# A change to a kernel

A Trainium2 kernel in raw Bass. Each change is traced through the code before it is run; then its result is given, and at the end why.

## The inputs

From the reference program:

~~~python
D_MODEL = 1024
BATCH = 1
SEQ = 1024
DEPTH = 1
DEC_BATCH = 8
DEC_SEQ = 4
PAST_LEN = 1024
PAGE_SIZE = 128
NSA_HEADS = 8
NSA_KV_HEADS = 2
NSA_GROUP = NSA_HEADS // NSA_KV_HEADS
HEAD_DIM = 64
NSA_WIDTH = NSA_HEADS * HEAD_DIM
NSA_KV_WIDTH = NSA_KV_HEADS * HEAD_DIM
CMP_BLOCK = 32
CMP_STRIDE = 16
CMP_HIDDEN = 64
SEL_BLOCK = 64
N_SEL = 16
WINDOW = 512
Q_BLOCK = 128
GDN_HEADS = 8
GDN_DK = 64
GDN_DV = 64
GDN_QK_WIDTH = GDN_HEADS * GDN_DK
GDN_WIDTH = GDN_HEADS * GDN_DV
CONV_W = 4
CONV_DIM = 2 * GDN_QK_WIDTH + GDN_WIDTH
GDN_CHUNK = 64
IN_SIZES = (NSA_WIDTH, 6 * NSA_KV_WIDTH, 3 * NSA_HEADS, NSA_WIDTH, CONV_DIM, GDN_HEADS, GDN_HEADS, GDN_WIDTH, 2 * D_MODEL)
IN_WIDTH = NSA_WIDTH + 6 * NSA_KV_WIDTH + 3 * NSA_HEADS + NSA_WIDTH + CONV_DIM + 2 * GDN_HEADS + GDN_WIDTH + 2 * D_MODEL
EPS = 1e-6
kernel_name = 'hybrid_nsa_gdn_step'
~~~

The reference program's inputs, by name, type and shape:

~~~text
x_prompt: float32 [1, 1024, 1024]
x_sample: float32 [8, 4, 1024]
cache_cmp_kv: float32 [1, 80, 128, 2, 2, 64]
cache_sel_kv: float32 [1, 80, 128, 2, 2, 64]
cache_win_kv: float32 [1, 8, 512, 2, 2, 64]
state_conv: float32 [1, 8, 3, 1536]
state_gdn: float32 [1, 8, 8, 64, 64]
page_table: int32 [8, 8]
c_prompt: float32 [1, 1024]
c_sample: float32 [8, 1024]
norm_g: float32 [1, 1024]
w_ada: float32 [1, 1024, 3072]
b_ada: float32 [1, 3072]
w_in: float32 [1, 1024, 5928]
cmp_pe_k: float32 [1, 32, 64]
cmp_w1_k: float32 [1, 32, 64, 64]
cmp_w2_k: float32 [1, 64, 64]
cmp_pe_v: float32 [1, 32, 64]
cmp_w1_v: float32 [1, 32, 64, 64]
cmp_w2_v: float32 [1, 64, 64]
conv_w: float32 [1, 4, 1536]
conv_b: float32 [1, 1536]
gdn_a_log: float32 [1, 8]
gdn_dt_bias: float32 [1, 8]
gdn_norm_g: float32 [1, 64]
w_o_nsa: float32 [1, 512, 1024]
w_o_gdn: float32 [1, 512, 1024]
w_out: float32 [1, 1024, 1024]
final_g: float32 [1024]
~~~

## The kernel

This version passes the check below. Parts that the changes do not touch are left out, as marked.

~~~python
from contextlib import ExitStack
import numpy as np
import concourse.bass as bass
from concourse import mybir
F32 = mybir.dt.float32
I32 = mybir.dt.int32
ALU = mybir.AluOpType
ACT = mybir.ActivationFunctionType
AX = mybir.AxisListType.X
P = 128
D_MODEL = 1024
SEQ = 1024
# ... lines 13 to 15 left out
KT = D_MODEL // P
TB = TOK // 3
QT = SEQ // P
H, HD = 8, 64
# ... lines 20 to 36 left out
def stage_input(nc, T):
    with ExitStack() as ctx:
        sb = lambda n, s, d=F32: ctx.enter_context(nc.sbuf_tensor(n, s, d))
# ... lines 40 to 51 left out
        adaP = ctx.enter_context(nc.psum_tensor("adaP", [P, 2, 512], F32))
        sumP = ctx.enter_context(nc.psum_tensor("sumP", [P, 3, 512], F32))
        trP = ctx.enter_context(nc.psum_tensor("trP", [P, 512], F32))
# ... lines 55 to 60 left out
        hT, gate, ones, ident = T["hT"], T["gate"], T["ones"], T["ident"]
        ada_rows = [ada[:, n, :] for n in range(4)] + [gate[:, n, :] for n in range(2)]
        by_sample = lambda k: hT[:, k, SEQ:TOK].rearrange("p (b t) -> p b t", b=NB)
        with nc.Block() as block:
            @block.sync
            def _(sp):
# ... lines 67 to 69 left out
                sp.dma_start(ident[:], T["in"]["ident"]).then_inc(ld_b, 16)
# ... lines 71 to 98 left out
            def _(pe):
# ... lines 100 to 107 left out
                for n in range(6):
                    if n == 4:
                        pe.wait_ge(ada_ready, 4)
                        pe.wait_ge(ld_b, 48)
                        for i in range(4):
                            mm = pe.transpose(trP[:, i * P:(i + 1) * P], ada[:, i, :], ident[:])
# ... lines 114 to 163 left out
def load_pairs(eng, T, pair, half, pages):
    for p in pages:
        page = eng.value_load(T["pages"][0:1, bass.ds(pair * (2 * NPAGE) + p, 1)], min_val=0, max_val=NPOOL - 1)
        eng.dma_start(T["xc"][half][:, p], T["in"]["cmp_pool"][bass.ds(page, 1)].rearrange("a p (k s n) -> (a p) k s n", k=2, s=16)).then_inc(T["ld_x"][half], 16)
def load_pages(eng, T, G, first, count, dst, pool, loaded):
    with eng.Fori(first, first + count) as i:
        page = eng.value_load(T["pages"][0:1, bass.ds(i + G * SG * NPAGE, 1)], min_val=0, max_val=NPOOL - 1)
        eng.dma_start(dst[:].rearrange("p b n t -> p (b n) t")[:, bass.ds(i, 1), :], pool[bass.ds(page, 1)].rearrange("a p t -> p a t")).then_inc(loaded, 16)
def stage_nsa_project(nc, T):
    with ExitStack() as ctx:
        sb = lambda n, s, d=F32: ctx.enter_context(nc.sbuf_tensor(n, s, d))
        sem = lambda n: ctx.enter_context(nc.semaphore(n))
        w = [sb(f"w{i}", [P, KT, 256]) for i in range(2)]
        wt, ld_wt, ld_pg = T["wt"], T["ld_wt"], T["ld_pg"]
        featP = [ctx.enter_context(nc.psum_tensor(f"featP{i}", [P, 3, 512], F32)) for i in range(2)]
        tokP = ctx.enter_context(nc.psum_tensor("tokP", [P, 2, 512], F32))
# ... lines 180 to 186 left out
        with nc.Block() as block:
            @block.sync
            def _(sp):
                for n, (blk, _, _, _, _) in enumerate(dests):
                    if n == 2:
# ... lines 192 to 195 left out
                        for half in range(2):
                            load_pairs(sp, T, half, half, range(2 * NPAGE))
# ... lines 198 to 201 left out
            def _(pe):
                pe.wait_ge(ld_wt, 32)
                for n, (t, h) in enumerate(tiles):
# ... lines 205 to 220 left out
            def _(dve):
                for n, (t, h) in enumerate(tiles):
# ... lines 223 to 231 left out
            def _(act):
                act.wait_ge(ld_pg, 32)
                for n, (_, dst, at, fn, scale) in enumerate(dests):
# ... lines 235 to 245 left out
def stage_compress(nc, T):
    with ExitStack() as ctx:
        sb = lambda n, s, d=F32: ctx.enter_context(nc.sbuf_tensor(n, s, d))
        sem = lambda n: ctx.enter_context(nc.semaphore(n))
# ... lines 250 to 254 left out
        trP = ctx.enter_context(nc.psum_tensor("trP2", [P, 2, 512], F32))
        preP = ctx.enter_context(nc.psum_tensor("preP", [P, 2, 512], F32))
        kvP = ctx.enter_context(nc.psum_tensor("kvP", [P, 2, 512], F32))
# ... lines 258 to 261 left out
        kvt, kvT, kcT, vc, ident = T["kvt"], T["kvT"], T["kcT"], T["vc"], T["ident"]
        BLK = [0, 1, 2, 4]
        with nc.Block() as block:
            @block.sync
            def _(sp):
# ... lines 267 to 272 left out
                for half in range(2):
                    sp.wait_ge(pre_prod, half + 2)
                    load_pairs(sp, T, 2 + half, half, range(NPAGE))
            @block.tensor
            def _(pe):
                for t in range(QT + 1):
# ... lines 279 to 281 left out
                    for n, c in list(enumerate(BLK))[0 if t < QT else 2:]:
                        mm = pe.transpose(trP[:, t % 2, n * P:n * P + m], kvt[0:m, t, c * P:(c + 1) * P], ident[0:m, 0:m])
# ... lines 284 to 303 left out
                with pe.Fori(0, NB // 4) as i:
                    for half in range(2):
                        pe.wait_ge(ld_x[half], i * (32 * NPAGE) + 32 * NPAGE)
                        conv(lambda kv, t: xc[half][:, :, kv, t, :], 1 - half, 128).then_inc(pre_prod, 1)
                    pe.wait_ge(cmp_ready, i * 2 + 1)
                    for half in range(2):
                        pe.wait_ge(hs_ready, i * 2 + half + 2)
                        up(1 - half, 2).then_inc(cmp_prod, 1)
# ... lines 312 to 333 left out
            def _(dve):
# ... lines 335 to 344 left out
                with dve.Fori(0, NB // 4) as i:
                    for half in range(2):
                        dve.wait_ge(cmp_prod, i * 2 + half + 2)
                        b, p_ = i * 4 + 2 * half, kvP[:, 1 - half]
                        dve.tensor_copy(kcT[:, bass.ds(b, 2), 0:NCMP], p_[:, 0:128].rearrange("p (a n) -> p a n", a=2)[:, :, 0:NCMP])
                        dve.tensor_copy(vc[:, bass.ds(b, 2), :], p_[0:NCMP, 128:384].rearrange("p (a n) -> p a n", a=2)).then_inc(cmp_ready, 1)
def stage_sample_attention(nc, T):
# ... lines 352 to 354 left out
    with ExitStack() as ctx:
        sb = lambda n, s, d=F32: ctx.enter_context(nc.sbuf_tensor(n, s, d))
        sem = lambda n: ctx.enter_context(nc.semaphore(n))
# ... lines 358 to 364 left out
        pT = sb("pT", [P, 15, P])
# ... lines 366 to 372 left out
        scoreP = ctx.enter_context(nc.psum_tensor("scoreP", [P, 4, 512], F32))
        ptP = ctx.enter_context(nc.psum_tensor("ptP", [P, 2, 512], F32))
        oP = ctx.enter_context(nc.psum_tensor("oP", [P, 512], F32))
        miscP = ctx.enter_context(nc.psum_tensor("miscP", [P, 512], F32))
# ... lines 377 to 381 left out
        ident, kvt, kvT, kcT, vc, zaT = T["ident"], T["kvt"], T["kvT"], T["kcT"], T["vc"], T["zaT"]
# ... lines 383 to 386 left out
        with nc.Block() as block:
# ... lines 388 to 401 left out
            def _(po):
                po.memset(qs[:], 0.0).then_inc(qs_zero, 1)
                po.wait_ge(qs_zero, 1)
                for g in range(2):
                    r = slice(g * HD, (g + 1) * HD)
# ... lines 407 to 416 left out
            def _(pe):
# ... lines 418 to 420 left out
                for G in range(NG):
# ... lines 422 to 433 left out
                    for n in range(3):
                        for b in range(SG):
                            keys = kW[:, b, :] if n == 2 else kS[:, b, 4 * n:4 * n + 4, :].rearrange("p n t -> p (n t)")
                            mm = pe.matmul(scoreP[32 * b:32 * b + 32, 1 + n, :], lhs(b), keys)
                    mm.then_inc(sel_s, 1)
                    pe.wait_ge(v, VG * G + 3)
                    pe.transpose(ptP[0:NCMP, 0, 0:P], sc[:, C:C + NCMP], ident[:]).then_inc(pt_ready, 1)
                    pe.wait_ge(pt_out, 5 * G + 1)
                    for b in range(SG):
                        pe.matmul(oP[32 * b:32 * b + 32, 0:P], pT[0:NCMP, 0, 32 * b:32 * b + 32], vc[:, G * SG + b, :])
                    pe.matmul(miscP[:, 32:48], pT[0:NCMP, 0, :], tab[0:NCMP, c_map:c_map + 16]).then_inc(imp_p, 1)
# ... lines 445 to 447 left out
                    for grp in range(2):
                        for n in range(4):
                            mm = pe.transpose(ptP[:, 1 - grp, n * P:(n + 1) * P], sc[:, S0 + (4 * grp + n) * P:S0 + (4 * grp + n + 1) * P], ident[:])
# ... lines 451 to 453 left out
                    for n in range(4):
                        mm = pe.transpose(ptP[:, 1, n * P:(n + 1) * P], sc[:, W0 + n * P:W0 + (n + 1) * P], ident[:])
                    mm.then_inc(pt_ready, 1)
                    pe.wait_ge(pt_out, 5 * G + 3)
                    pe.transpose(ptP[0:NS, 0, 0:P], sc[:, S1:S1 + NS], ident[:])
                    pe.transpose(ptP[0:NS, 0, P:2 * P], sc[:, W1:W1 + NS], ident[:]).then_inc(pt_ready, 1)
# ... lines 460 to 464 left out
                    quads = [slice(32 * b, 32 * b + 32) for b in range(SG)]
                    for n in range(8):
                        for b, c in enumerate(quads):
                            pe.matmul(oP[c, P:2 * P], pT[:, 1 + n, c], vS[:, b, n, :], start=(n == 0), stop=False, skip_group_check=True)
                    for c in quads:
                        pe.matmul(oP[c, P:2 * P], pT[0:NS, 9, c], kvt[0:NS, QT, 3 * P:4 * P], start=False, stop=True, skip_group_check=True)
                    for n in range(4):
                        for b, c in enumerate(quads):
                            pe.matmul(oP[c, 2 * P:3 * P], pT[:, 10 + n, c], vW[:, b, n, :], start=(n == 0), stop=False, skip_group_check=True)
                    for c in quads:
                        mm = pe.matmul(oP[c, 2 * P:3 * P], pT[0:NS, 14, c], kvt[0:NS, QT, 5 * P:6 * P], start=False, stop=True, skip_group_check=True)
                    mm.then_inc(o_done, 1)
                    pe.wait_ge(v, VG * G + 17)
                    pe.transpose(miscP[:, P:2 * P], oz[:].rearrange("p g d -> p (g d)"), ident[:]).then_inc(o_done, 1)
                    pe.wait_ge(v, VG * G + 18)
            @block.scalar
            def _(act):
                act.activation(gts[:], kvt[0:NS, QT, 6 * P:6 * P + 24], ACT.Sigmoid).then_inc(gate_sig, 1)
                for G in range(NG):
# ... lines 484 to 489 left out
                    for k, (m, dst, src) in enumerate([
                            (P, pT[:, 1:5, :], ptP[:, 1, :].rearrange("p (n t) -> p n t", n=4)),
                            (P, pT[:, 5:9, :], ptP[:, 0, :].rearrange("p (n t) -> p n t", n=4)),
                            (P, pT[:, 10:14, :], ptP[:, 1, :].rearrange("p (n t) -> p n t", n=4)),
                            (NS, pT[0:NS, 9:15:5, :], ptP[0:NS, 0, 0:2 * P].rearrange("p (n t) -> p n t", n=2))]):
# ... lines 495 to 497 left out
            def _(dve):
# ... lines 499 to 505 left out
                for G in range(NG):
                    n_v = [VG * G]
                    def done(ins):
                        ins.then_inc(v, 1)
                        n_v[0] += 1
                    def settle():
                        dve.wait_ge(v, n_v[0])
                    dve.wait_ge(cmp_s, G + 1)
                    dve.wait_ge(gate_row, G + 1)
                    link(dve.tensor_tensor(sc[:, C:C + NCMP], scoreP[:, 0, 0:NCMP], tab[:, c_cmp:c_cmp + NCMP], ALU.add))
                    done(dve.tensor_reduce(sm[:, 0:1], sc[:, C:C + NCMP], AX, ALU.max, negate=True))
                    link(dve.tensor_tensor(g3[:], miscP[:, 0:24].rearrange("p (h c) -> p c h", c=3), tab[:, c_hm:c_hm + H].unsqueeze(1).to_broadcast([P, 3, H]), ALU.mult))
                    link(dve.tensor_reduce(sm[:, 10:13], g3[:], AX, ALU.add))
                    dve.wait_ge(e, 3 * G + 1)
                    done(dve.reciprocal(sm[:, 6:7], sm[:, 1:2]))
                    settle()
                    link(dve.tensor_scalar(sc[:, C:C + NCMP], sc[:, C:C + NCMP], sm[:, 6:7], None, ALU.mult))
                    done(dve.scalar_tensor_tensor(sc[:, C:C + NCMP], sc[:, C:C + NCMP], TINY, sc[:, C:C + NCMP], ALU.is_ge, ALU.mult))
                    dve.wait_ge(pt_ready, 5 * G + 1)
                    dve.tensor_copy(pT[0:NCMP, 0, :], ptP[0:NCMP, 0, 0:P]).then_inc(pt_out, 1)
                    dve.wait_ge(imp_p, 2 * G + 1)
                    done(dve.tensor_copy(imp_r[:], miscP[:, 32:48]))
                    dve.wait_ge(imp_p, 2 * G + 2)
                    imp = miscP[:, 65:79]
                    link(dve.tensor_reduce(sm[:, 7:8], imp, AX, ALU.min))
                    link(dve.scalar_tensor_tensor(drop[:, 0, 0:14], imp, sm[:, 7:8], tab[:, c_io + 1:c_io + 15], ALU.is_equal, ALU.mult))
                    link(dve.tensor_reduce(sm[:, 8:9], drop[:, 0, 0:14], AX, ALU.max))
                    link(dve.tensor_scalar(drop[:, 1, :], tab[:, c_io:c_io + 16], sm[:, 8:9], NEG, ALU.is_equal, ALU.mult))
                    dve.wait_ge(sel_s, G + 1)
                    link(dve.tensor_tensor(sc[:, S0:S1].rearrange("p (b n) -> p b n", b=2), scoreP[:, 1:3, :], tab[:, c_sel:c_sel + NK].rearrange("p (b n) -> p b n", b=2), ALU.add), wait=False)
                    link(dve.tensor_tensor(sc[:, S1:W0], scoreP[:, 0, 64:96], tab[:, c_new + 32 * G:c_new + 32 * G + 32], ALU.add))
                    s3 = sc[:, S0:S1].rearrange("p (b n) -> p b n", b=16)
                    link(dve.tensor_tensor(s3, s3, drop[:, 1, :].unsqueeze(2).to_broadcast([P, 16, 64]), ALU.add))
                    done(dve.tensor_reduce(sm[:, 2:3], sc[:, S0:W0], AX, ALU.max, negate=True))
                    link(dve.tensor_tensor(sc[:, W0:W1], scoreP[:, 3, :], tab[:, c_win:c_win + WIN], ALU.add), wait=False)
                    link(dve.tensor_tensor(sc[:, W1:END], scoreP[:, 0, 96:128], tab[:, c_new + 32 * G:c_new + 32 * G + 32], ALU.add))
                    done(dve.tensor_reduce(sm[:, 4:5], sc[:, W0:END], AX, ALU.max, negate=True))
                    dve.wait_ge(e, 3 * G + 3)
                    done(dve.reciprocal(sm[:, 13:14], sm[:, 3:4]))
                    done(dve.reciprocal(sm[:, 14:15], sm[:, 5:6]))
                    settle()
                    done(dve.tensor_tensor(sm[:, 11:13], sm[:, 11:13], sm[:, 13:15], ALU.mult))
                    settle()
                    done(dve.tensor_scalar(sm[:, 16:19], sm[:, 10:13], tab[:, c_m:c_m + 1], None, ALU.mult))
                    done(dve.tensor_scalar(sm[:, 19:22], sm[:, 10:13], tab[:, c_m + 1:c_m + 2], None, ALU.mult))
                    settle()
                    dve.wait_ge(o_done, 2 * G + 1)
                    for c in range(3):
                        for g in range(2):
                            src, k = oP[:, c * P + g * HD:c * P + (g + 1) * HD], sm[:, 16 + 3 * g + c:17 + 3 * g + c]
                            if c == 0:
                                done(dve.tensor_scalar(oz[:, g, :], src, k, None, ALU.mult))
                            else:
                                done(dve.scalar_tensor_tensor(oz[:, g, :], src, k, oz[:, g, :], ALU.mult, ALU.add))
                        if c < 2:
                            settle()
                    dve.wait_ge(o_done, 2 * G + 2)
                    ot = miscP[:, P:2 * P].rearrange("p (b g j t) -> p g b j t", b=SG, g=2, j=NJ)
                    link(dve.tensor_copy(half_o[:], ot[:, 0]))
                    link(dve.tensor_tensor(half_o[:], half_o[:], ot[:, 1], ALU.add))
                    zs = zaT[:, :, SEQ + G * SG * NT:SEQ + (G + 1) * SG * NT].rearrange("p j (b t) -> p b j t", b=SG)
                    done(dve.tensor_tensor(zs, zs, half_o[:], ALU.mult))
                    assert n_v[0] == VG * (G + 1)
                    settle()
def stage_prompt_attention(nc, T):
    W_MAX = WIN + P
    PAIRS = QT * NJ
    U = 2 * PAIRS
    RING = 3
    head_slope = lambda g, j: 0.5 ** (g * NJ + j + 1)
    def at(u):
        return u // 2 // NJ, u // 2 % NJ, u % 2
    def width(u):
        i, _, kind = at(u)
        return min((i + 1) * P, W_MAX) if kind else (i + 1) * P
    compressed = lambda i: 8 * i + 7
    def blocks(u):
        i, _, kind = at(u)
        n = width(u) // P
        keys = [(kind, c * P, P, i + 1 - n + c) for c in range(n)]
        return keys + ([(2, W_MAX, compressed(i), None)] if kind else [])
    groups = [[blocks(u)[n:n + 2] for n in range(0, len(blocks(u)), 2)] for u in range(U)]
    base = [sum(len(g) for g in groups[:u]) for u in range(U + 1)]
# ... lines 589 to 611 stand in the diff
        pt_ready, pt_act, pt_dve, pv_done, z_done = sem("ppt_ready"), sem("ppt_act"), sem("ppt_dve"), sem("pv_done"), sem("z_done")
        kvt, kvT, kcT, vc, qT, zaT, ident = T["kvt"], T["kvT"], T["kcT"], T["vc"], T["qT"], T["zaT"], T["ident"]
        half = [slice(0, HD), slice(HD, P)]
        def copied(eng, k):
            if owner[k]:
                eng.wait_ge(pt_act, by_act[k + 1])
            else:
                eng.wait_ge(pt_dve, by_dve[k + 1])
        def copy_out(eng, u, k, done, write):
# ... lines 621 to 634 stand in the diff
            def _(sp):
                load_pages(sp, T, 0, 0, SG * NPAGE, T["kS"], T["in"]["sel_k"], T["ld_k"])
                load_pages(sp, T, 0, 0, SG * NPAGE, T["vS"], T["in"]["sel_v"], T["ld_v"])
                o, sel = T["out"], lambda c: slice(c * 2 * P, (c + 1) * 2 * P)
                rows = lambda ap: ap.rearrange("a b t k g d -> (a b t) (k g d)")
                sp.dma_start(rows(o["cmp_p"]).rearrange("(n p) c -> p n c", p=P), kvt[:, 0:QT, sel(0)]).then_inc(st_kv, 16)
                sp.dma_start(rows(o["sel_p"]).rearrange("(n p) c -> p n c", p=P), kvt[:, 0:QT, sel(1)]).then_inc(st_kv, 16)
                sp.dma_start(rows(o["win_p"]).rearrange("(n p) c -> p n c", p=P), kvt[:, QT // 2:QT, sel(2)]).then_inc(st_kv, 16)
                sp.dma_start(rows(o["cmp_s"]), kvt[0:NS, QT, sel(0)]).then_inc(st_kv, 16)
                sp.dma_start(rows(o["sel_s"]), kvt[0:NS, QT, sel(1)]).then_inc(st_kv, 16)
                win = o["win_s"].rearrange("a b t k g d -> (a b) t (k g d)")
                for b in range(NB):
                    sp.dma_start(win[b, WIN - NT:WIN, :], kvt[b * NT:(b + 1) * NT, QT, sel(2)]).then_inc(st_kv, 16)
                sp.dma_start(win[:, 0:WIN - NT, :], T["in"]["cache_win"][:, NT:WIN, :]).then_inc(st_kv, 16)
                sp.wait_ge(st_kv, 16 * (6 + NB))
            @block.tensor
            def _(pe):
                def scores(u):
                    i, j, kind = at(u)
                    n = width(u)
                    k0 = (i + 1) * P - n
                    q = lambda g: qT[half[g], j, i * P:(i + 1) * P]
                    if u:
                        pe.wait_ge(biased, 2 * u)
                    last = [None, None]
                    for c in range(0, n, 512):
                        m = min(512, n - c)
                        for g in range(2):
                            last[g] = pe.matmul(sP[g][:, c // 512, 0:m], q(g), kvT[half[g], kind, k0 + c:k0 + c + m])
                    if kind:
                        for g in range(2):
                            last[g] = pe.matmul(sP[g][:, 1, P:P + compressed(i)], q(g), kcT[half[g], NB, 0:compressed(i)])
                    for g in range(2):
                        last[g].then_inc(score_prod[g], 1)
# ... lines 669 to 679 stand in the diff
                    copied(pe, k)
                    if k == base[2 * p] and p >= 2:
                        pe.wait_ge(z_done, p - 1)
                    grp = groups[u][k - base[u]]
# ... lines 684 to 703 stand in the diff
                    i, j, kind = at(u)
                    act.wait_ge(biased, 2 * u + g + 1)
                    x = ss[:, u % RING, g, 0:width(u)]
                    e = act.activation(x, x, ACT.Exp, bias=low[:, u % 4, g, 0:1], scale=-1.0, accum_out=sums[:, u % 4, g, 0:1])
                    if kind:
                        x = ss[:, u % RING, g, W_MAX:W_MAX + compressed(i)]
                        e = act.activation(x, x, ACT.Exp, bias=low[:, u % 4, g, 1:2], scale=-1.0, accum_out=sums[:, u % 4, g, 1:2])
                    e.then_inc(exped, 1)
                exps(0, 0)
                exps(0, 1)
                exps(1, 0)
                for u in range(U):
                    if u + 1 < U:
                        exps(u + 1, 1)
                    for k in range(base[u], base[u + 1]):
                        if owner[k]:
                            copy_out(act, u, k, pt_act, lambda dst, src: act.activation(dst, src, ACT.Copy))
                    if u + 2 < U:
                        exps(u + 2, 0)
            @block.vector
            def _(dve):
                dve.wait_ge(T["ld_d"], 64)
                def bias(u, g):
                    i, j, kind = at(u)
                    n = width(u)
                    table = dist_w[:, W_MAX - n:] if kind and n == W_MAX else dist[:, SEQ - n:]
                    dve.wait_ge(score_prod[g], u + 1)
                    if u >= RING:
                        dve.wait_ge(pt_ready, base[u - RING + 1])
                    flat = sP[g][:].rearrange("p a b -> p (a b)")
                    x = dve.tensor_tensor_reduce(out=ss[:, u % RING, g, 0:n], in0=flat[:, 0:n], in1=table, scale=-head_slope(g, j), scalar=GUARD,
                                                 op0=ALU.add, op1=ALU.min, accum_out=low[:, u % 4, g, 0:1])
                    if kind:
                        c = slice(W_MAX, W_MAX + compressed(i))
                        x = dve.tensor_tensor_reduce(out=ss[:, u % RING, g, c], in0=flat[:, c], in1=dist_c[:, i, 0:compressed(i)], scale=-head_slope(g, j), scalar=GUARD,
                                                     op0=ALU.add, op1=ALU.min, accum_out=low[:, u % 4, g, 1:2])
                    x.then_inc(biased, 1)
                def invert(u, g):
                    i, j, kind = at(u)
                    dve.wait_ge(exped, 2 * u + g + 1)
                    s = sums[:, u % 4, g, 0:1 + kind]
                    if kind and i == 0:
                        dve.tensor_scalar(s, s, 1e-30, None, ALU.max).then_inc(floored, 1)
                        dve.wait_ge(floored, u + g)
                    dve.reciprocal(inv[:, u % 4, g, 0:1 + kind], s).then_inc(inverted, 1)
# ... lines 749 to 755 stand in the diff
                bias(1, 0)
                invert(0, 1)
                bias(1, 1)
                invert(1, 0)
                for u in range(U):
                    if u + 1 < U:
                        invert(u + 1, 1)
                    if u + 2 < U:
                        bias(u + 2, 0)
                        bias(u + 2, 1)
                    if u % 2 == 0 and u:
                        gate_output(u // 2 - 1)
                    mine = [k for k in range(base[u], base[u + 1]) if not owner[k]]
                    for k in mine[:1]:
                        copy_out(dve, u, k, pt_dve, dve.tensor_copy)
                    if u + 2 < U:
                        invert(u + 2, 0)
                    for k in mine[1:]:
                        copy_out(dve, u, k, pt_dve, dve.tensor_copy)
                gate_output(PAIRS - 1)
            @block.gpsimd
            def _(po):
                def weigh(u, g):
                    i, j, kind = at(u)
                    gate = lambda c: gates[:, i, 3 * (g * NJ + j) + c:3 * (g * NJ + j) + c + 1]
                    po.wait_ge(inverted, 2 * u + g + 1)
                    x = ss[:, u % RING, g, 0:width(u)]
                    po.tensor_scalar(x, x, inv[:, u % 4, g, 0:1], gate(1 + kind), ALU.mult, ALU.mult).then_inc(scaled, 1)
                def weigh_compressed(u, g):
                    i, j, kind = at(u)
                    x = ss[:, u % RING, g, W_MAX:W_MAX + compressed(i)]
                    gate = gates[:, i, 3 * (g * NJ + j):3 * (g * NJ + j) + 1]
                    po.tensor_scalar(x, x, inv[:, u % 4, g, 1:2], gate, ALU.mult, ALU.mult).then_inc(scaled, 1)
                for u in range(U):
                    for g in range(2):
                        weigh(u, g)
                    if u % 2:
                        for g in range(2):
                            weigh_compressed(u, g)
def stage_gdn_project(nc, T):
    with ExitStack() as ctx:
        sb = lambda n, s, d=F32: ctx.enter_context(nc.sbuf_tensor(n, s, d))
        sem = lambda n: ctx.enter_context(nc.semaphore(n))
        NTI = QT + 1
        w = [sb(f"gw{i}", [P, KT, 256]) for i in range(2)]
        raw = [sb(f"raw{i}", [P, CW]) for i in range(2)]
        st = sb("cst", [P, 12, NB, 3])
        cwt = sb("cwt", [P, 12, 5])
        tail = sb("ctail", [P, 12, 3 + 3 * NB])
        sq = sb("gsq", [P, 512])
        ss = sb("gss", [P, NTI, 16])
        ab = sb("gab", [P, 2, H])
        ga = sb("ga", [P, 3, NTI, H])
        fP = [ctx.enter_context(nc.psum_tensor(f"gfP{i}", [P, 3, 512], F32)) for i in range(2)]
        qP = ctx.enter_context(nc.psum_tensor("gqP", [P, 2, 512], F32))
        ld_w, ld_first = [sem(f"gld_w{i}") for i in range(2)], sem("gld_first")
        ld_c, ld_g, prod, z_read, raw_ready, st_ready = sem("gld_c"), sem("gld_g"), sem("gprod"), sem("gz_read"), sem("raw_ready"), sem("gst_ready")
        taps, conv_ready, tail_ready, u_ready, st_out = sem("taps"), sem("conv_ready"), sem("tail_ready"), sem("u_ready"), sem("gst_out")
        turned, copied, sq_ready, ss_ready, root_ready, clear = sem("gturned"), sem("gcopied"), sem("gsq_ready"), sem("gss_ready"), sem("groot"), sem("gclear")
        e, step, norm_step = sem("ge"), sem("gstep"), sem("gnorm_step")
        hT, uT, zbT, ident, qkv, ab_t = T["hT"], T["uT"], T["zbT"], T["ident"], T["qkv"], T["ab_t"]
        NZ, NF = NJ, 12
        blocks = [10, 11] + list(range(4, 10))
        TURN_AFTER = {5: 0, 9: 1}
        rows = lambda t: P if t < QT else NS
        samples = lambda r: r[:, SEQ + 3:CW].rearrange("p (b t) -> p b t", b=NB)
        with nc.Block() as block:
            @block.sync
            def _(sp):
                for n, blk in enumerate(blocks):
                    if n >= 2:
                        sp.wait_ge(prod, 2 * (n - 1))
                    src = T["in"]["w_feat"][blk].rearrange("p (k n) -> p k n", k=KT)
                    if n == 0:
                        sp.dma_start(w[0][:, :, 0:P], src[:, :, 0:P]).then_inc(ld_first, 16)
                        sp.dma_start(w[0][:, :, P:2 * P], src[:, :, P:2 * P]).then_inc(ld_w[0], 16)
                    else:
                        sp.dma_start(w[n % 2][:], src).then_inc(ld_w[n % 2], 16)
                    if n == 1:
                        sp.dma_start(st[:], T["in"]["conv_state"]).then_inc(ld_c, 16)
# ... lines 836 to 842 left out
            def _(pe):
                def turn(c):
                    pe.wait_ge(u_ready, 4 * (c + 1))
                    for t in range(NTI):
                        n, m = NTI * c + t, rows(t)
                        if n >= 2:
                            pe.wait_ge(copied, n - 1)
                        for f in range(4):
                            mm = pe.transpose(qP[0:m, n % 2, f * P:(f + 1) * P], uT[:, 4 * c + f, t * P:t * P + m], ident[:])
                        mm.then_inc(turned, 1)
                for g in range(NZ + NF):
# ... lines 854 to 862 left out
                    if g - NZ in TURN_AFTER:
                        turn(TURN_AFTER[g - NZ])
                turn(2)
# ... lines 866 to 878 left out
            def _(act):
# ... lines 880 to 894 left out
                def copy_out(c, tiles):
                    for t in tiles:
                        n, m = NTI * c + t, rows(t)
                        act.wait_ge(turned, n + 1)
                        act.activation(qkv[0:m, t, c, :], qP[0:m, n % 2, :], ACT.Copy).then_inc(copied, 1)
                def root(c):
                    act.wait_ge(norm_step, 2 if c == 0 else 5)
                    act.activation(ss[:, :, H * c:H * (c + 1)], ss[:, :, H * c:H * (c + 1)], ACT.Sqrt).then_inc(root_ready, 1)
# ... lines 903 to 922 left out
            def _(dve):
                dve.memset(ss[:], 1.0).then_inc(clear, 1)
# ... lines 925 to 954 left out
                def square_sums(c, t):
                    n, m = NTI * c + t, rows(t)
                    x = qkv[0:m, t, c, :]
                    dve.wait_ge(copied, n + 1)
# ... lines 959 to 962 left out
                    dve.tensor_reduce(ss[0:m, t, H * c:H * (c + 1)], sq[0:m].rearrange("p (h d) -> p h d", d=HD), AX, ALU.add).then_inc(ss_ready, 1)
                sums_after = {6: [(0, t) for t in range(3)], 7: [(0, t) for t in range(3, 6)], 8: [(0, t) for t in range(6, NTI)],
                              10: [(1, t) for t in range(6)], 11: [(1, t) for t in range(6, NTI)]}
                def inverse_squares(c):
                    part = ss[:, :, H * c:H * (c + 1)]
# ... lines 968 to 972 left out
                def normalise(c):
                    dve.wait_ge(root_ready, c + 1)
                    if c == 0:
                        dve.tensor_scalar(ss[:, :, 0:H], ss[:, :, 0:H], HD ** -0.5, None, ALU.mult).then_inc(norm_step, 1)
                        dve.wait_ge(norm_step, 3)
                    for t in range(NTI):
                        m = rows(t)
                        x = qkv[0:m, t, c].rearrange("p (h d) -> p h d", d=HD)
                        dve.tensor_tensor(x, x, ss[0:m, t, H * c:H * (c + 1)].unsqueeze(2).to_broadcast([m, H, HD]), ALU.mult)
# ... lines 982 to 991 left out
def stage_gdn_scan(nc, T):
    with ExitStack() as ctx:
        sb = lambda n, s, d=F32: ctx.enter_context(nc.sbuf_tensor(n, s, d))
        sem = lambda n: ctx.enter_context(nc.semaphore(n))
        ps = lambda n, b: ctx.enter_context(nc.psum_tensor(n, [P, b, 512], F32))
        NTI = QT + 1
# ... lines 998 to 1032 left out
        qkv, ab_t, ident, ones, og = T["qkv"], T["ab_t"], T["ident"], T["ones"], T["og"]
        pair_rows = [slice(0, HD), slice(HD, P)]
# ... lines 1035 to 1043 left out
        def tiles(eng, prepare, body):
            prepare(0, 0, 0, P)
            body(0, 0, P, 0, P)
            with eng.Fori(1, QT - 1) as t:
# ... lines 1048 to 1051 left out
        with nc.Block() as block:
# ... lines 1053 to 1104 left out
            def _(pe):
# ... lines 1106 to 1118 left out
                def turn(t, ahead, m, ns):
                    from_ = [src[0:m, 1], kb[0:m, 0], src[0:m, 0], kb[0:m, 1], kb[0:m, 2]]
                    for n in ns:
                        if n == 0:
                            pe.wait_ge(scaled, count(t, 3, 3, ahead))
                            pe.wait_ge(dec_in, count(t, 1, 1, ahead))
                        if n >= 2:
                            pe.wait_ge(t_out, count(t, 5, n - 1, ahead))
                        for j in range(NJ):
                            mm = pe.transpose(Bk[:, 2 + n % 2, j * P:j * P + m], from_[n][:, j * P:(j + 1) * P], ident[0:m, 0:m])
                        mm.then_inc(t_done, 1)
                def kk(t, ahead, m, a):
                    pe.wait_ge(t_out, count(t, 5, 5 if a else 3, ahead))
                    for j in (2 * a, 2 * a + 1):
                        for h2, rows_ in enumerate(pair_rows):
                            mm = pe.matmul(Bk[0:m, 2 * a + h2, j % 2 * 256:j % 2 * 256 + 2 * m], kT[rows_, j, 0:m], kq[rows_, j, :, 0:m])
                    mm.then_inc(kk_done, 1)
                def prepare(t, ahead, smp, m):
                    rows(t, ahead, smp, m)
                    turn(t, ahead, m, range(5))
                    kk(t, ahead, m, 0)
                    kk(t, ahead, m, 1)
                def body(t, smp, m, smp_next, m_next):
                    hh = lambda a: range(4 * a, 4 * a + 4)
                    for a in range(2):
                        pe.wait_ge(lt_ready, count(t, 2, 1 + a))
                        for h in hh(a):
                            mm = pe.transpose(A[0:m, turn_bank(0, a), h % 4 * P:h % 4 * P + m], xt[0:m, h, 0:m], ident[0:m, 0:m])
                        mm.then_inc(mm_done, 1)
                    nl = levels_of(smp)
                    for li in range(nl):
# ... lines 1150 to 1166 left out
                        if m_next and 2 <= li <= 4:
                            turn(t, 1, m_next, ((0, 1), (2,), (3, 4))[li - 2])
                        if li < nl - 1:
                            for a in range(2):
                                pe.wait_ge(dv_out, count(t, 4 * NL, 4 * li + 3 + a))
                                for h in hh(a):
                                    mm = pe.transpose(A[0:m, a, h % 4 * P:h % 4 * P + m], x[0:m, h, 0:m], ident[0:m, 0:m])
# ... lines 1174 to 1269 left out
            def _(dve):
# ... lines 1271 to 1289 left out
                def lower(t, ahead, m):
                    dve.wait_ge(dec_ready, count(t, 1, 1, ahead))
                    for a in range(2):
                        hs = slice(4 * a, 4 * a + 4)
# ... lines 1294 to 1300 left out
                        dve.tensor_tensor(xt[0:m, hs, 0:m], bch(ident[0:m, 0:m], m), xt[0:m, hs, 0:m], ALU.subtract).then_inc(lt_ready, 1)
                def attention(t, ahead, m):
                    for a in range(2):
                        hs = slice(4 * a, 4 * a + 4)
# ... lines 1305 to 1311 left out
                def body(t, smp, m, smp_next, m_next):
# ... lines 1313 to 1319 left out
                    for li in range(nl):
                        for a in range(2):
                            hs = slice(4 * a, 4 * a + 4)
# ... lines 1323 to 1325 left out
                        for a in range(2):
                            hs = slice(4 * a, 4 * a + 4)
# ... lines 1328 to 1397 left out
def stage_gdn_and_output(nc, T):
    with nc.sbuf_tensor("qkv", [P, QT + 1, 3, 512], F32) as qkv:
        T["qkv"] = qkv
        with nc.sbuf_tensor("uT", [P, 12, TOK], F32) as uT:
# ... lines 1402 to 1406 left out
def stage_output(nc, T):
    with ExitStack() as ctx:
        sb = lambda n, s, d=F32: ctx.enter_context(nc.sbuf_tensor(n, s, d))
        sem = lambda n: ctx.enter_context(nc.semaphore(n))
        NTI = QT + 1
# ... lines 1412 to 1416 left out
        gP = ctx.enter_context(nc.psum_tensor("ogP", [P, 3, 512], F32))
        oP = ctx.enter_context(nc.psum_tensor("ooP", [P, 3, 512], F32))
# ... lines 1419 to 1424 left out
        turnP = ctx.enter_context(nc.psum_tensor("turnP", [P, 2, 512], F32))
        ld_n, sq_ready, ss_ready, root_ready, normed, turned, z_done, norm_step = (sem("n" + x) for x in ("ld", "sq_ready", "ss_ready", "root", "normed", "turned", "z_done", "step"))
        ld_wf = sem("ld_wf")
        og, ident = T["og"], T["ident"]
# ... lines 1429 to 1436 left out
        U = 2 * KT
        with nc.Block() as block:
# ... lines 1439 to 1464 left out
            def _(pe):
                def turn_outputs():
                    for t in range(NTI):
                        m = rows(t)
                        pe.wait_ge(normed, t + 1)
                        if t >= 2:
                            pe.wait_ge(z_done, t - 1)
                        for j in range(NJ):
                            mm = pe.transpose(turnP[:, t % 2, j * P:j * P + m], og[0:m, t, j * P:(j + 1) * P], ident[0:m, 0:m])
                        mm.then_inc(turned, 1)
                    pe.wait_ge(z_done, NTI)
                for u in range(U):
# ... lines 1477 to 1499 left out
                    for k in range(NJ):
                        for b in range(3):
                            mm = pe.matmul(oP[:, b, 0:TB], wo[f % 2][:, c, k, :], src[:, k, b * TB:(b + 1) * TB], start=(k == 0), stop=(k == NJ - 1))
                    mm.then_inc(o_prod, 1)
            @block.scalar
            def _(act):
# ... lines 1506 to 1512 left out
                for u in range(U):
# ... lines 1514 to 1518 left out
            def _(dve):
                def finish(t):
# ... lines 1521 to 1523 left out
                    dve.tensor_tensor(z, z, turnP[:, t % 2, :].rearrange("p (j t) -> p j t", j=NJ)[:, :, 0:m], ALU.mult).then_inc(z_done, 1)
# ... lines 1525 to 1542 left out
                for u in range(U):
# ... lines 1544 to 1554 left out
                    dve.tensor_tensor(dst.rearrange("p (b t) -> p b t", b=3), oP[:, :, 0:TB], sg[u % 2][:].rearrange("p (b t) -> p b t", b=3), ALU.mult).then_inc(o_out, 1)
# ... lines 1556 to 1559 left out
        with ExitStack() as ctx2:
            sb = lambda n, s, d=F32: ctx2.enter_context(nc.sbuf_tensor(n, s, d))
            sem = lambda n: ctx2.enter_context(nc.semaphore(n))
# ... lines 1563 to 1566 left out
            bank = lambda t: (gP if t % 2 == 0 else oP)
# ... lines 1568 to 1617 left out
def build(nc, ins, outs):
    T = {"in": ins, "out": outs}
    with ExitStack() as ctx:
        def sb(name, shape, dt=F32):
            T[name] = ctx.enter_context(nc.sbuf_tensor(name, shape, dt))
# ... lines 1623 to 1626 left out
        sb("ident", [P, P])
# ... lines 1628 to 1630 left out
        with ExitStack() as nsa:
# ... lines 1632 to 1651 left out
            with ExitStack() as part:
                T["kS"] = part.enter_context(nc.sbuf_tensor("kS", [P, SG, NPAGE, PAGE], F32))
# ... lines 1654 to 1658 left out
def layouts(inp):
# ... lines 1660 to 1677 left out
    o["ident"] = np.eye(P, dtype=f)
# ... lines 1679 to 1780 left out
~~~

## The check

Each version is built for the chip and then run in the instruction-level simulator with its race detector on. The run must end, and the outputs must be finite and agree with the reference within bounds. A version can fail by a data race, a semaphore race, a deadlock, NaN or inf, wrong values, a read of memory that it has not written, or a refusal by the build. The simulator fills memory that was never written with NaN and refuses most reads of bytes that still belong to an earlier tile.

## Change 1, to the kernel above

~~~diff
--- before.py
+++ after.py
@@ -589,23 +589,26 @@
     by_act, by_dve, owner = [0], [0], []
     for u in range(U):
         for n in range(len(groups[u])):
-            mine = n < (len(groups[u]) + 1) // 2
+            mine = len(owner) % 2 == 0
             owner.append(mine)
             by_act.append(by_act[-1] + mine)
             by_dve.append(by_dve[-1] + (not mine))
+    BATCH = 3
+    PT_RING = 2 * BATCH
     scaled_before = lambda u: 6 * (u // 2) + 2 * (u % 2)
     with ExitStack() as ctx:
         sb = lambda n, s, d=F32: ctx.enter_context(nc.sbuf_tensor(n, s, d))
         sem = lambda n: ctx.enter_context(nc.semaphore(n))
         dist, dist_w, dist_c, gates = T["dist"], T["dist_w"], T["dist_c"], T["gates"]
         ss = sb("ss", [P, RING, 2, SEQ])
-        pT = [sb(f"ppT{i}", [P, 4, P]) for i in range(4)]
+        pT = [sb(f"ppT{i}", [P, 4, P]) for i in range(PT_RING)]
         low = sb("low", [P, 4, 2, 2])
         sums = sb("sums", [P, 4, 2, 2])
         inv = sb("inv", [P, 4, 2, 2])
         sP = [ctx.enter_context(nc.psum_tensor(f"sP{g}", [P, 2, 512], F32)) for g in range(2)]
-        tP = ctx.enter_context(nc.psum_tensor("tP", [P, 2, 512], F32))
-        oP = ctx.enter_context(nc.psum_tensor("poP", [P, 2, 512], F32))
+        tP = ctx.enter_context(nc.psum_tensor("tP", [P, BATCH, 512], F32))
+        oP = ctx.enter_context(nc.psum_tensor("poP", [P, 512], F32))
+        out_cols = lambda p: slice(p % 2 * P, (p % 2 + 1) * P)
         st_kv = sem("st_kv")
         score_prod = [sem(f"score_prod{g}") for g in range(2)]
         biased, exped, inverted, scaled, floored = sem("biased"), sem("exped"), sem("inverted"), sem("p_scaled"), sem("floored")
@@ -621,14 +624,14 @@
             full = [x for x in groups[u][k - base[u]] if x[0] != 2]
             rest = [x for x in groups[u][k - base[u]] if x[0] == 2]
             eng.wait_ge(pt_ready, k + 1)
-            if k >= 4:
-                eng.wait_ge(pv_done, 2 * (k - 3))
+            if k >= PT_RING:
+                eng.wait_ge(pv_done, 2 * (k - PT_RING + 1))
             if full:
                 n = 2 * len(full)
-                x = write(pT[k % 4][:, 0:n, :], tP[:, k % 2, 0:n * P].rearrange("p (n t) -> p n t", t=P))
+                x = write(pT[k % PT_RING][:, 0:n, :], tP[:, k % BATCH, 0:n * P].rearrange("p (n t) -> p n t", t=P))
             for _, _, keys, _ in rest:
                 n = 2 * len(full)
-                x = write(pT[k % 4][0:keys, n:n + 2, :], tP[0:keys, k % 2, n * P:(n + 2) * P].rearrange("p (n t) -> p n t", t=P))
+                x = write(pT[k % PT_RING][0:keys, n:n + 2, :], tP[0:keys, k % BATCH, n * P:(n + 2) * P].rearrange("p (n t) -> p n t", t=P))
             x.then_inc(done, 1)
         with nc.Block() as block:
             @block.sync
@@ -669,11 +672,11 @@
                 def turn(u, k):
                     grp = groups[u][k - base[u]]
                     pe.wait_ge(scaled, scaled_before(u) + (4 if grp[-1][0] == 2 else 2))
-                    if k >= 2:
-                        copied(pe, k - 2)
+                    if k >= BATCH:
+                        copied(pe, k - BATCH)
                     for m, (_, c, keys, _) in enumerate(grp):
                         for g in range(2):
-                            mm = pe.transpose(tP[0:keys, k % 2, (2 * m + g) * P:(2 * m + g + 1) * P], ss[:, u % RING, g, c:c + keys], ident[:])
+                            mm = pe.transpose(tP[0:keys, k % BATCH, (2 * m + g) * P:(2 * m + g + 1) * P], ss[:, u % RING, g, c:c + keys], ident[:])
                     mm.then_inc(pt_ready, 1)
                 def values(u, k):
                     p = u // 2
@@ -684,20 +687,25 @@
                     for m, (br, c, keys, tile) in enumerate(grp):
                         for g in range(2):
                             v = vc[0:keys, NB, half[g]] if br == 2 else kvt[:, tile, (3 + 2 * br) * P + g * HD:(3 + 2 * br) * P + (g + 1) * HD]
-                            mm = pe.matmul(oP[half[g], p % 2, 0:P], v, pT[k % 4][0:keys, 2 * m + g, :],
+                            mm = pe.matmul(oP[half[g], out_cols(p)], v, pT[k % PT_RING][0:keys, 2 * m + g, :],
                                            start=(k == base[2 * p] and m == 0), stop=(br == 2), skip_group_check=True)
                             if m == len(grp) - 1:
                                 mm.then_inc(pv_done, 1)
+                unit = [u for u in range(U) for _ in groups[u]]
+                batches = [range(k, min(k + BATCH, len(unit))) for k in range(0, len(unit), BATCH)]
                 scores(0)
                 scores(1)
-                for u in range(U):
-                    if u + 2 < U:
-                        scores(u + 2)
-                    for k in range(base[u], base[u + 1]):
-                        turn(u, k)
-                        if k:
-                            values(u if k > base[u] else u - 1, k - 1)
-                values(U - 1, base[U] - 1)
+                for n, batch in enumerate(batches):
+                    for k in batch:
+                        if k == base[unit[k]] and unit[k] + 2 < U:
+                            scores(unit[k] + 2)
+                    for k in batch:
+                        turn(unit[k], k)
+                    if n:
+                        for k in batches[n - 1]:
+                            values(unit[k], k)
+                for k in batches[-1]:
+                    values(unit[k], k)
             @block.scalar
             def _(act):
                 def exps(u, g):
@@ -749,7 +757,7 @@
                 def gate_output(p):
                     dve.wait_ge(pv_done, 2 * base[2 * p + 2])
                     z = zaT[:, p % NJ, p // NJ * P:(p // NJ + 1) * P]
-                    dve.tensor_tensor(z, z, oP[:, p % 2, 0:P], ALU.mult).then_inc(z_done, 1)
+                    dve.tensor_tensor(z, z, oP[:, out_cols(p)], ALU.mult).then_inc(z_done, 1)
                 bias(0, 0)
                 bias(0, 1)
                 invert(0, 0)
~~~

### Trace

1. Hunks in order.
- Setup: `mine` becomes `len(owner) % 2 == 0`. `BATCH = 3` and `PT_RING = 6` are new. `ppT` has six buffers, `tP` three banks, and `poP` one bank in place of two, with `out_cols(p)` choosing 128 of its columns.
- `copy_out`: the `pv_done` wait and the indices use `PT_RING`; the `tP` index uses `BATCH`.
- `turn`: waits on `copied(pe, k - BATCH)` and writes `tP[..., k % BATCH, ...]`.
- `values`: writes `oP[half[g], out_cols(p)]`. The PE main loop is rebuilt over `batches`: all due `scores`, then all `turn`s, then the previous batch's `values`.
- `gate_output`: reads `oP[:, out_cols(p)]`.

2. PSUM space. `sP` holds 2 tensors of 2 banks = 4, `tP` 3, `oP` 1. The sum is 8 banks, exactly the 8 of a partition. The two extra `ppT` buffers add 2 x 4 x 128 x 4 = 4096 bytes per partition. The SBUF total of this stage cannot be formed, because the persistent tensors and allocations of `build` are partly left out.

3. Ownership. For k = 0, 1, 2, 3 `owner` is True, False, True, False. `by_act` is [0,1,1,2,2] and `by_dve` is [0,0,1,1,2]. `copied(eng, k)` waits `by_act[k + 1]` or `by_dve[k + 1]`; for k=1 this is `pt_dve` 1 and for k=2 `pt_act` 2. Both engines visit their k in rising order, so the counts name the right copy. No mismatch here. A unit with one group may now give DVE the copy and ACT none, and the lists `mine[:1]`, `mine[1:]` accept an empty list.

4. Rings. Copy k writes `pT[k % 6]` last read by values(k - 6). The wait `pv_done >= 2 * (k - 5)` is for k=6 the value 2, that is both `g` increments of values(0). That is the right count. `turn(k)` reuses bank k % 3 after copy k - 3: k=3 waits for `copied(pe, 0)`. That also is right.

5. Unit sizes, needed for the new loop. `at(u)` gives i = u // 2 // NJ. With 8 heads in two groups NJ is 4 (its definition is not printed, but two `g` and `H = 8` fit). Units 0 to 7 have i = 0. Unit 0, kind 0: `width` 128, one block, one group. Unit 1, kind 1: width min(128, 640) = 128, one block plus the compressed one, two blocks, one group. Unit 2 is as unit 0. So `base` begins [0, 1, 2, 3, 4] and `unit` begins [0, 1, 2, 3]. Batch 0 is k = 0, 1, 2.

6. First trip on PE. The queue begins with scores(0) and scores(1), then the `scores` loop of batch 0:
- k=0: `k == base[0]`, gives scores(2).
- k=1: `k == base[1]`, gives scores(3).
- k=2: `k == base[2]`, gives scores(4).
Only afterwards come turn(0,0), turn(1,1), turn(2,2). In the old loop turn(0) stood between scores(2) and scores(3), and turn(1) before scores(4). Can scores(3) and scores(4) pass with no turn done?

7. Waits in `scores(u)`: `pe.wait_ge(biased, 2 * u)`. scores(1) needs 2, scores(2) needs 4, scores(3) needs 6, scores(4) needs 8. Each `bias(u, g)` adds one, so 8 needs bias(0) to bias(3), both groups.

8. DVE side. The prologue issues bias(0), bias(1) and inverts (0,0), (0,1), (1,0). The first three exps, (0,0), (0,1) and (1,0), precede the ACT loop and depend only on `biased`, so these finish and `biased` is 4. Loop u=0: invert(1,1) needs `exped` 4. ACT at u=0 issues exps(1,1) before any copy, so it comes. bias(2,0) and bias(2,1) need `score_prod` 3, from scores(2), which passed at 4. With `u >= RING` false for 2, they run and `biased` is 6. scores(3) passes. `mine` is empty for u=0, since k=0 is ACT's. Then invert(2,0) waits `exped >= 5`.

9. ACT side. After exps(1,1) the loop at u=0 runs `copy_out(act, 0, 0, ...)`, whose first wait is `eng.wait_ge(pt_ready, 1)`. exps(2,0), which would make `exped` 5, stands after it. `pt_ready` is incremented only by `turn`, and turn(0) stands behind scores(4) on PE.

10. The cycle. PE: scores(4) waits for `biased` 8, which is at 6. DVE: invert(2,0) waits for `exped` 5, which is at 4. ACT: copy of k=0 waits for `pt_ready` 1, which is at 0. PE would raise it only after scores(4). Is there a way round through reordering? MATMULs complete in program order and the semaphore waits stand in the PE queue; the reorder window of the Trainium skill's TensorE page pulls only LDWEIGHTS ahead. No route. GpSimd's `weigh` feeds `scaled`, not `biased`, so it cannot help.

11. Second barrier, independent of the copies: bias(3) carries `dve.wait_ge(pt_ready, base[u - RING + 1])` = `base[1]` = 1. So even with ACT and DVE unblocked, `biased` could not reach 8 before turn(0). Three single-group units in one batch ask for a fourth unit of bias while `ss` has only three ring slots.

12. Remaining place: the single bank of `oP`. gate_output(p) reads its columns after `pv_done >= 2 * base[2 * p + 2]`, while values of pair p + 1 wait only for `z_done >= p` (from p - 1 at the new p, and no wait at p = 1). So PE can write that bank, in the same quadrants, while DVE reads pair p. The Trainium skill's PSUM page calls this a collision even at disjoint columns. The first read of this kind needs values of pair 0 finished (k = 1) and pair 1 under way (k = 2), long after batch 0's scores. The `start=True` of pair p + 1 clears only the bits, and pair p's accumulation has ended in PE order, so the sums themselves stand.

13. Weighing. The bank conflict on `oP` is real but lies beyond the point where PE stops: no `values` is issued before batch 1. The stop at scores(4) in batch 0 needs no particular timing and holds on every schedule. The forecast is a deadlock among PE, DVE and ACT at the start of the prompt attention stage.

Verdict before the run: it deadlocks (chance of passing: 2 in 100).

### Result

The version deadlocked.

~~~text
DeadlockException: Deadlock detected!
simulate(): machine quiescent with 66 timeline(s) still parked — deadlock:
  core 0 I-2307: parked on SemWait { wait: SyncWait { sync_type: semaphore, id: 126, ant_name: Some("biased"), wait_mode: sem_ge_imm, wait_value: Some(8), wait_reg: None }, receive_overhead_ns: 29 }
  core 0 I-4314: parked on SemWait { wait: SyncWait { sync_type: semaphore, id: 131, ant_name: Some("ppt_ready"), wait_mode: sem_ge_imm, wait_value: Some(1), wait_reg: None }, receive_overhead_ns: 8 }
~~~

## Trying a fix

Step 10 found it: `biased` 8 is the wait of scores(4), `ppt_ready` 1 that of copy 0 behind it. This repair puts each turn after its own scores, and delays `gate_output`, whose `pv_done` values now follow up to five later turns. Step 12's bank overlap is mended too.

~~~diff
--- before.py
+++ after.py
@@ -596,4 +596,5 @@
     BATCH = 3
     PT_RING = 2 * BATCH
+    gate_before = lambda p: ((base[2 * p + 2] - 1) // BATCH + 2) * BATCH
     scaled_before = lambda u: 6 * (u // 2) + 2 * (u % 2)
     with ExitStack() as ctx:
@@ -682,6 +683,6 @@
                     p = u // 2
                     copied(pe, k)
-                    if k == base[2 * p] and p >= 2:
-                        pe.wait_ge(z_done, p - 1)
+                    if k == base[2 * p] and p >= 1:
+                        pe.wait_ge(z_done, p)
                     grp = groups[u][k - base[u]]
                     for m, (br, c, keys, tile) in enumerate(grp):
@@ -700,5 +701,4 @@
                         if k == base[unit[k]] and unit[k] + 2 < U:
                             scores(unit[k] + 2)
-                    for k in batch:
                         turn(unit[k], k)
                     if n:
@@ -767,4 +767,7 @@
                 invert(1, 0)
                 for u in range(U):
+                    for p in range(PAIRS):
+                        if base[u] <= gate_before(p) < base[u + 1]:
+                            gate_output(p)
                     if u + 1 < U:
                         invert(u + 1, 1)
@@ -772,6 +775,4 @@
                         bias(u + 2, 0)
                         bias(u + 2, 1)
-                    if u % 2 == 0 and u:
-                        gate_output(u // 2 - 1)
                     mine = [k for k in range(base[u], base[u + 1]) if not owner[k]]
                     for k in mine[:1]:
@@ -781,5 +782,7 @@
                     for k in mine[1:]:
                         copy_out(dve, u, k, pt_dve, dve.tensor_copy)
-                gate_output(PAIRS - 1)
+                for p in range(PAIRS):
+                    if gate_before(p) >= base[U]:
+                        gate_output(p)
             @block.gpsimd
             def _(po):
~~~

scores(4) now follows turn(1), so copy 0 and bias(3) can run. Pair p is gated at the top of the unit holding the first group two batches after its last; every turn before its values needs only earlier DVE units, since a unit has at most four groups. The stricter `z_done` wait keeps PE off the bank that DVE reads. The risk is a missed cycle around that wait or the six `ppT` buffers; no space is added. Chance of passing: 88 in 100.

The patched version passed the check.

The run confirms that the patched version ends with outputs in bounds; it was not run on a chip. The reordering cures the reported deadlock. The failed version too had each turn after its own scores; what the repair needed for the reported cycle was turn(0) ahead of scores(4). No run tested the moved gates or the stricter `z_done` wait alone. Given up are the grouping of a batch's `scores` before its turns and the overlap of a pair's gating with the next pair's `values`, so the two halves of `out_cols` no longer buy anything.

## Why change 1 failed

Each engine runs its queue in order, so a step hoisted above a `turn` must need nothing that the turn releases. The rule comes from the code: in-order queues and semaphore waits. Before the change turn(`base[u]`) stood right after scores(u + 2) and ahead of scores(u + 3). A chip would hang too, since nothing else raises these semaphores and the TensorE page lets only LDWEIGHTS move ahead.

The trace in hindsight. The forecast was right. Steps 6 to 10 decided it. The message confirms the two wait values; the counts reached, 6 on `biased` and 4 on `exped`, are recounted from the code. Step 5 took NJ as 4 from a definition not printed, yet any NJ of at least 2 gives the same first four units. Step 2 left the SBUF sum open; the build produced a program, so space did not stop it.

The trace did not follow a later cycle. With only the first one mended, scores(6) at k = 4 would wait for bias(5), which stands behind gate_output(0) on DVE. That gate waits for `pv_done` 4, and values(0) and values(1) come after the turns of batch 1. No run showed it.

Step 12's fault was not run either. The patched version does not have it: `if k == base[2 * p] and p >= 1:` with `pe.wait_ge(z_done, p)` makes each new pair wait for the gate of the pair before.

To carry over. When a loop that interleaves producing and draining steps is regrouped into batches, take the smallest units at the start and check that no step hoisted ahead of the drain waits on a count which, through the other engines' queues and the ring depth, needs that drain first. Then check the consumers of whatever the batches delay.
